# Triangular block inverse: transposed factor obtained by transposing the updated one on the tensor engine, with PSUM evacuation moved to the scalar engine

A Trainium2 kernel in raw Bass, reviewed for correctness before it was run.

## The reference

~~~python
import math
import jax, jax.numpy as jnp
from jax import lax
import numpy as np
D_MODEL = 1024
BATCH = 1
SEQ = 512
DEPTH = 1
HEAD_DIM = 64
SB_HEADS = 8
SB_WIDTH = SB_HEADS * HEAD_DIM
RW_HEADS = 8
RW_WIDTH = RW_HEADS * HEAD_DIM
DECAY_LORA = 64
ICLR_LORA = 64
GATE_LORA = 160
N_BRANCHES = 2
SHIFT_WIDTH = 3 * RW_WIDTH + DECAY_LORA + ICLR_LORA + GATE_LORA
IN_COLS = 3 * SB_WIDTH + SHIFT_WIDTH + N_BRANCHES * D_MODEL
N_GROUPS = 4
EXPERTS_PER_GROUP = 8
N_EXPERTS = N_GROUPS * EXPERTS_PER_GROUP
TOP_K_IN_GROUP = 2
D_EXPERT = 512
Q_BLOCK = 128
NORM_EPS = 1e-6
GN_EPS = 64e-5
L2_EPS = 1e-12
kernel_name = 'hybrid_stickbreak_rwkv7_hmoe_block'
def rmsnorm(x, g):
    xf = x.astype(jnp.float32)
    inv = lax.rsqrt(jnp.mean(xf * xf, axis=-1, keepdims=True) + NORM_EPS)
    return (xf * inv).astype(x.dtype) * g
def stick_breaking_attention(q, k, v):
    seq_len = q.shape[2]
    scale = 1.0 / math.sqrt(q.shape[-1])
    outs = []
    for i in range(seq_len // Q_BLOCK):
        q0 = i * Q_BLOCK
        n_keys = q0 + Q_BLOCK
        qb = q[:, :, q0:n_keys].astype(jnp.float32)
        kb = k[:, :, :n_keys].astype(jnp.float32)
        vb = v[:, :, :n_keys].astype(jnp.float32)
        z = jnp.einsum('bhqd,bhkd->bhqk', qb, kb) * scale
        t_idx = q0 + jnp.arange(Q_BLOCK)[:, None]
        s_idx = jnp.arange(n_keys)[None, :]
        strict = s_idx < t_idx
        log_keep = jnp.where(strict, jax.nn.log_sigmoid(-z), 0.0)
        later = lax.cumsum(log_keep, axis=3, reverse=True) - log_keep
        att = jnp.where(strict, jnp.exp(jax.nn.log_sigmoid(z) + later), 0.0)
        outs.append(jnp.einsum('bhqk,bhkd->bhqd', att, vb).astype(v.dtype))
    return jnp.concatenate(outs, axis=2)
def token_shift(p, mu):
    prev = jnp.pad(p[:, :-1], ((0, 0), (1, 0), (0, 0)))
    return p + mu * (prev - p)
def rwkv7_time_mix(cols, shift_mu, w0, w_decay_up, a0, w_iclr_up, w_gate_up, k_k, k_a, r_k, lnx_w, lnx_b):
    b, s, _ = cols.shape
    xs = token_shift(cols, shift_mu)
    r, k, v, wd, ad, gd = jnp.split(
        xs, [RW_WIDTH, 2 * RW_WIDTH, 3 * RW_WIDTH, 3 * RW_WIDTH + DECAY_LORA,
             3 * RW_WIDTH + DECAY_LORA + ICLR_LORA], axis=-1)
    w = -jax.nn.softplus(-(w0 + jnp.tanh(wd) @ w_decay_up)) - 0.5
    decay = jnp.exp(-jnp.exp(w.astype(jnp.float32)))
    a = jax.nn.sigmoid(a0 + ad @ w_iclr_up)
    g = jax.nn.sigmoid(gd) @ w_gate_up
    kk = k * k_k
    k = k * (1.0 + (a - 1.0) * k_a)
    def heads(t):
        return t.astype(jnp.float32).reshape(b, s, RW_HEADS, HEAD_DIM)
    r_h, k_h, v_h, a_h, kk_h, dec_h = heads(r), heads(k), heads(v), heads(a), heads(kk), heads(decay)
    kk_h = kk_h / jnp.maximum(jnp.sqrt(jnp.sum(kk_h * kk_h, axis=-1, keepdims=True)), L2_EPS)
    vec_a = -kk_h
    vec_b = kk_h * a_h
    def step(state, inp):
        r_t, dec_t, k_t, v_t, a_t, b_t = inp
        sa = jnp.einsum('bhvk,bhk->bhv', state, a_t)
        state = (state * dec_t[:, :, None, :] + sa[..., None] * b_t[:, :, None, :]
                 + v_t[..., None] * k_t[:, :, None, :])
        return state, jnp.einsum('bhvk,bhk->bhv', state, r_t)
    tm = lambda t: jnp.moveaxis(t, 1, 0)
    state0 = jnp.zeros((b, RW_HEADS, HEAD_DIM, HEAD_DIM), jnp.float32)
    _, y = lax.scan(step, state0, (tm(r_h), tm(dec_h), tm(k_h), tm(v_h), tm(vec_a), tm(vec_b)))
    y = jnp.moveaxis(y, 0, 1)
    mean = jnp.mean(y, axis=-1, keepdims=True)
    var = jnp.mean(jnp.square(y - mean), axis=-1, keepdims=True)
    yn = ((y - mean) * lax.rsqrt(var + GN_EPS)).reshape(b, s, RW_WIDTH)
    yn = yn * lnx_w.astype(jnp.float32) + lnx_b.astype(jnp.float32)
    bonus = jnp.sum(r_h * k_h * r_k.astype(jnp.float32), axis=-1, keepdims=True) * v_h
    out = (yn + bonus.reshape(b, s, RW_WIDTH)) * g.astype(jnp.float32)
    return out.astype(cols.dtype)
def hybrid_mixer(h, w_in, gate_bias, shift_mu, w0, w_decay_up, a0, w_iclr_up, w_gate_up,
                 k_k, k_a, r_k, lnx_w, lnx_b, w_o_sb, w_o_rw, w_out):
    b, s, _ = h.shape
    p = h @ w_in
    q, k, v, rw_cols, gate_logits = jnp.split(
        p, [SB_WIDTH, 2 * SB_WIDTH, 3 * SB_WIDTH, 3 * SB_WIDTH + SHIFT_WIDTH], axis=-1)
    to_bhsd = lambda t: t.reshape(b, s, SB_HEADS, HEAD_DIM).transpose(0, 2, 1, 3)
    y_sb = stick_breaking_attention(to_bhsd(q), to_bhsd(k), to_bhsd(v))
    y_sb = y_sb.transpose(0, 2, 1, 3).reshape(b, s, SB_WIDTH)
    y_rw = rwkv7_time_mix(rw_cols, shift_mu, w0, w_decay_up, a0, w_iclr_up, w_gate_up,
                          k_k, k_a, r_k, lnx_w, lnx_b)
    gates = jax.nn.sigmoid(gate_logits + gate_bias)
    g_sb, g_rw = jnp.split(gates, 2, axis=-1)
    merged = g_sb * (y_sb @ w_o_sb) + g_rw * (y_rw @ w_o_rw)
    return merged @ w_out
def hierarchical_moe(h, w_group, w_router, w_up1, w_up3, w_down):
    b, s, d = h.shape
    t = h.reshape(b * s, d)
    n = t.shape[0]
    group_logits = (t @ w_group).astype(jnp.float32)
    group_prob = jax.nn.softmax(group_logits, axis=-1)
    group_sel = jnp.argmax(group_logits, axis=-1)
    group_w = jnp.max(group_prob, axis=-1, keepdims=True)
    expert_logits = (t @ w_router).astype(jnp.float32).reshape(n, N_GROUPS, EXPERTS_PER_GROUP)
    in_group = jnp.einsum('nge,ng->ne', expert_logits, jax.nn.one_hot(group_sel, N_GROUPS, dtype=jnp.float32))
    top_p, top_i = lax.top_k(jax.nn.softmax(in_group, axis=-1), TOP_K_IN_GROUP)
    top_p = top_p / jnp.sum(top_p, axis=-1, keepdims=True)
    expert_ids = group_sel[:, None] * EXPERTS_PER_GROUP + top_i
    combine = jnp.sum(jax.nn.one_hot(expert_ids, N_EXPERTS, dtype=jnp.float32)
                      * (group_w * top_p)[..., None], axis=1).astype(t.dtype)
    y = jnp.zeros_like(t)
    for e in range(N_EXPERTS):
        hid = jax.nn.silu(t @ w_up1[e]) * (t @ w_up3[e])
        y = y + combine[:, e:e + 1] * (hid @ w_down[e])
    return y.reshape(b, s, d)
def setup_inputs(seed: int = 0) -> dict:
    key = jax.random.key(seed)
    ks = jax.random.split(key, 32)
    f32 = jnp.float32
    L = DEPTH
    def nrm(k, shape, scale):
        return jax.random.normal(k, shape, f32) * scale
    return {
        'x': nrm(ks[0], (BATCH, SEQ, D_MODEL), 1.0),
        'c': nrm(ks[1], (BATCH, D_MODEL), 1.0),
        'w_mod': nrm(ks[2], (L, D_MODEL, 6 * D_MODEL), 0.5 * D_MODEL ** -0.5),
        'b_mod': nrm(ks[3], (L, 6 * D_MODEL), 0.01),
        'norm_gains': 1.0 + nrm(ks[4], (L, 4, D_MODEL), 0.02),
        'w_in': nrm(ks[5], (L, D_MODEL, IN_COLS), D_MODEL ** -0.5),
        'gate_bias': nrm(ks[6], (L, N_BRANCHES * D_MODEL), 0.01),
        'shift_mu': jax.random.uniform(ks[7], (L, SHIFT_WIDTH), f32),
        'w0': nrm(ks[8], (L, RW_WIDTH), 0.5),
        'w_decay_up': nrm(ks[9], (L, DECAY_LORA, RW_WIDTH), 0.5 * DECAY_LORA ** -0.5),
        'a0': nrm(ks[10], (L, RW_WIDTH), 0.1),
        'w_iclr_up': nrm(ks[11], (L, ICLR_LORA, RW_WIDTH), ICLR_LORA ** -0.5),
        'w_gate_up': nrm(ks[12], (L, GATE_LORA, RW_WIDTH), GATE_LORA ** -0.5),
        'k_k': 0.85 + nrm(ks[13], (L, RW_WIDTH), 0.05),
        'k_a': 1.0 + nrm(ks[14], (L, RW_WIDTH), 0.05),
        'r_k': nrm(ks[15], (L, RW_HEADS, HEAD_DIM), 0.1),
        'lnx_w': 1.0 + nrm(ks[16], (L, RW_WIDTH), 0.02),
        'lnx_b': nrm(ks[17], (L, RW_WIDTH), 0.01),
        'w_o_sb': nrm(ks[18], (L, SB_WIDTH, D_MODEL), SB_WIDTH ** -0.5),
        'w_o_rw': nrm(ks[19], (L, RW_WIDTH, D_MODEL), RW_WIDTH ** -0.5),
        'w_out': nrm(ks[20], (L, D_MODEL, D_MODEL), D_MODEL ** -0.5),
        'w_group': nrm(ks[21], (L, D_MODEL, N_GROUPS), D_MODEL ** -0.5),
        'w_router': nrm(ks[22], (L, D_MODEL, N_EXPERTS), D_MODEL ** -0.5),
        'w_up1': nrm(ks[23], (L, N_EXPERTS, D_MODEL, D_EXPERT), D_MODEL ** -0.5),
        'w_up3': nrm(ks[24], (L, N_EXPERTS, D_MODEL, D_EXPERT), D_MODEL ** -0.5),
        'w_down': nrm(ks[25], (L, N_EXPERTS, D_EXPERT, D_MODEL), D_EXPERT ** -0.5),
    }
def reference(x, c, w_mod, b_mod, norm_gains, w_in, gate_bias, shift_mu, w0, w_decay_up, a0,
              w_iclr_up, w_gate_up, k_k, k_a, r_k, lnx_w, lnx_b, w_o_sb, w_o_rw, w_out,
              w_group, w_router, w_up1, w_up3, w_down):
    for l in range(DEPTH):
        mod = jax.nn.silu(c) @ w_mod[l] + b_mod[l]
        sh1, sc1, gt1, sh2, sc2, gt2 = [m[:, None, :] for m in jnp.split(mod, 6, axis=-1)]
        h = rmsnorm(x, norm_gains[l, 0]) * (1.0 + sc1) + sh1
        y = hybrid_mixer(h, w_in[l], gate_bias[l], shift_mu[l], w0[l], w_decay_up[l], a0[l],
                         w_iclr_up[l], w_gate_up[l], k_k[l], k_a[l], r_k[l], lnx_w[l], lnx_b[l],
                         w_o_sb[l], w_o_rw[l], w_out[l])
        x = x + gt1 * rmsnorm(y, norm_gains[l, 1])
        h = rmsnorm(x, norm_gains[l, 2]) * (1.0 + sc2) + sh2
        y = hierarchical_moe(h, w_group[l], w_router[l], w_up1[l], w_up3[l], w_down[l])
        x = x + gt2 * rmsnorm(y, norm_gains[l, 3])
    return x
_drawn_inputs = setup_inputs
def setup_inputs(seed=0):
    import zlib
    import numpy as np
    out = dict(_drawn_inputs(seed))
    spreads = {}
    factors = {'gate_bias': 7.372, 'k_k': 4.407, 'lnx_w': 3.122, 'lnx_b': 8.0}
    for name, (base, spread) in spreads.items():
        noise = np.random.default_rng([zlib.crc32(name.encode()), seed]).standard_normal(out[name].shape)
        drawn = base * np.exp(spread * noise) if base else spread * noise
        out[name] = __import__('jax').numpy.asarray(drawn.astype(out[name].dtype))
    for name, factor in factors.items():
        out[name] = (out[name] * factor).astype(out[name].dtype)
    return out
~~~

## The kernel before

This version passed the check below.

Parts that the change does not touch are left out, as marked.

~~~python
from contextlib import ExitStack
import numpy as np
import concourse.bass as bass
from concourse import mybir
F32 = mybir.dt.float32
F32R = mybir.dt.float32r
I32 = mybir.dt.int32
ALU = mybir.AluOpType
ACT = mybir.ActivationFunctionType
AX = mybir.AxisListType.X
P = 128
T = 512
D = 1024
KD = D // P
NT = T // P
W = 512
FT = W // P
HD = 64
NH = 8
C = 64
NCH = T // C
E = 32
EG = 8
NG = 4
CAP = 64
NSET = 3
LOOPED = 30
MAXO = 18
LAST = LOOPED + MAXO
MAXB = LAST + E - LOOPED
NOWHERE = 4096
DECAY = float(np.exp(-0.5))
BIG = 1e30
COL_Q, COL_K, COL_V = 0, W, 2 * W
COL_RW = 3 * W
COL_LORA = COL_RW + 3 * W
N_LORA = 288
COL_GATE = COL_LORA + N_LORA
OFF = [0, 512, 1024, 896]
WID = [T - P * j for j in range(NT)]
ZW = 1280
# ... lines 42 to 44 left out
CONST = {}
# ... lines 46 to 49 left out
NCONST = _at
NEARLY = CONST["ntri"][0]
_rows = [("mu", 15), ("w0", 4), ("a0", 4), ("kk", 4), ("ka", 4), ("rk", 4), ("lnw", 4), ("lnb", 4), ("gb", 16),
         ("bl", 32), ("gl", 24)]
NROW = sum(w for _, w in _rows)
_pw = _rows + [("c", 8), ("bmod", 16), ("g0", 8), ("silc", 8), ("omka", 4), ("A1", 8), ("SH1", 8), ("ss", 16), ("rs", 16),
               ("modc", 32)]
PAR = {}
# ... lines 58 to 61 left out
NPAR = _at
# ... lines 63 to 91 left out
def build(nc, x, c, w_mod, b_mod, gains, w_in, gate_bias, shift_mu, w0, w_decay_up, a0, w_iclr_up, w_gate_up,
# ... lines 93 to 95 left out
    with ctx:
        def sb(name, shape, dt=F32):
            return ctx.enter_context(nc.sbuf_tensor(name, shape, dt))
        def sem(name):
            return ctx.enter_context(nc.semaphore(name))
        h2_dram = nc.dram_tensor("h2_rows", [T, D], F32, kind="Internal").ap()
        mod_dram = nc.dram_tensor("late_rows", [4, D], F32, kind="Internal").ap()
# ... lines 103 to 105 left out
        with (nc.sbuf_tensor("results", [P, D], F32R) as yo, nc.sbuf_tensor("key_rows", [P, 2, T], F32) as key_rows,
              nc.sbuf_tensor("key_diagonals", [P, 2, NT, P], F32) as key_diag):
            pass
        with nc.sbuf_tensor("h2_tiles", [P, 2, D], F32) as h2tok:
            pass
        h_lo_first = sb("h_lower_first", [P, 6, T], F32R)
        with (nc.sbuf_tensor("w_upper", [P, 3, KD, P], F32R) as w_hi, nc.sbuf_tensor("h_lower_last", [P, 2, T], F32R) as h_lo_last,
              nc.sbuf_tensor("w_lower1", [P, 4096], F32R) as w_lo1, nc.sbuf_tensor("w_lower2", [P, 4096], F32R) as w_lo2,
              nc.sbuf_tensor("between0", [P, 6 * 2048], F32), nc.sbuf_tensor("wo1_lower", [P, KD, T], F32R) as wo1_lower,
              nc.sbuf_tensor("between1", [P, 7 * 2048], F32), nc.sbuf_tensor("h_upper", [P, KD, T], F32R) as h_hi):
            pass
        with nc.sbuf_tensor("m_lower", [P, KD, T], F32R) as m_lower:
            pass
        with (nc.sbuf_tensor("over0", [P, 4096], F32), nc.sbuf_tensor("wo0_lower", [P, KD, 512], F32R) as wo0_lower,
              nc.sbuf_tensor("over1", [P, 4096 + 1024], F32), nc.sbuf_tensor("m_upper0", [P, 2, 512], F32R) as m_upper0,
              nc.sbuf_tensor("beside_rows", [P, 2048], F32), nc.sbuf_tensor("m_upper2", [P, 4, 512], F32R) as m_upper2,
              nc.sbuf_tensor("over2", [P, 6 * 2048], F32), nc.sbuf_tensor("wo0_upper0", [P, 4, 512], F32R) as wo0_upper0,
              nc.sbuf_tensor("over3", [P, 2048], F32), nc.sbuf_tensor("wo0_upper1", [P, 4, 512], F32R) as wo0_upper1,
              nc.sbuf_tensor("over4", [P, 2048], F32), nc.sbuf_tensor("m_upper1", [P, 2, 512], F32R) as m_upper1,
              nc.sbuf_tensor("over5", [P, 3072], F32), nc.sbuf_tensor("wo1_upper", [P, KD, 512], F32R) as wo1_upper):
            pass
        with (nc.sbuf_tensor("on0", [P, 3 * 4096 + 2048], F32), nc.sbuf_tensor("orw_upper0", [P, 2, D], F32R) as orw_upper0,
              nc.sbuf_tensor("on1", [P, 6 * 2048], F32), nc.sbuf_tensor("orw_upper1", [P, 2, D], F32R) as orw_upper1,
              nc.sbuf_tensor("on2", [P, 2048], F32), nc.sbuf_tensor("y_lower", [P, FT, T], F32R) as y_lo,
              nc.sbuf_tensor("on3", [P, 3 * 2048], F32), nc.sbuf_tensor("orw_lower1", [P, 2, D], F32R) as orw_lower1):
            pass
        ring = sb("ring", [P, 3, 4096])
        with nc.sbuf_tensor("under_gates", [P, 2 * 2048], F32), nc.sbuf_tensor("gate_upper", [P, 2, KD, P], F32R) as gate_hi:
            pass
        with nc.sbuf_tensor("below", [P, 10 * 2048], F32), nc.sbuf_tensor("sp_parts", [P, 4, ZW], F32R) as sp_parts:
            pass
        with nc.sbuf_tensor("under_back", [P, 12 * 2048 + 512], F32), nc.sbuf_tensor("back", [P, NSET, T], F32R) as back:
# ... lines 138 to 142 left out
        PC = sb("PC", [P, FT * NCH])
        ST = sb("ST", [P, 2, FT * HD])
        SDZ = sb("SDZ", [P, 2, FT * HD])
# ... lines 146 to 152 left out
        ps = ctx.enter_context(nc.psum_tensor("ps", [P, 8, 512], F32))
# ... lines 154 to 171 left out
        s_B, s_Kd, s_bonus = 3, 7, 5
        s_MT, s_X, s_XT, s_Mak, s_Mrb, s_Mrk, s_W = 10, 11, 12, 14, 3, 7, 6
        s_H, s_y, s_y2 = 6, 10, 12
        s_orw = (11, 14)
        s_rows, s_x1 = 0, 3
        wlo = S(s_ka)[:, 0:3 * W].rearrange("p (a n) -> p a n", a=3)
        AR = S(s_AR, 2).rearrange("p (f c a t) -> p f c a t", f=FT, c=NCH, a=2)
        lora = S(s_lora, 1).rearrange("p (a t) -> p a t", a=4)
        tok = {i: arena[:, i, :].rearrange("p (c f d) -> p c f d", c=NCH, f=FT) for i in (s_Vt, s_Bt, s_Kt, s_H)}
        chk = {i: arena[:, i, :].rearrange("p (f c t) -> p f c t", f=FT, c=NCH)
               for i in (s_MT, s_X, s_XT, s_Mak, s_Mrb, s_Mrk, s_W, s_B, s_Kd)}
        eb = S(s_scr, 3)
        e_buf, l_buf = ([eb[:, ZW * i:ZW * i + ZW] for i in (j, j + 1)] for j in (0, 2))
# ... lines 185 to 265 left out
        N_RW = len(proj_tiles)
        proj_tiles += [(name, P * f, P) for name in ("AQ", "AK") for f in range(FT)]
        N_UNITS = len(proj_tiles) + KD // 2
# ... lines 269 to 275 left out
        z_done, log_ready, sp_ready, sp_masked, cum_done, att_ready, att_masked, av_all, ysb_ready = (
            sem(n) for n in ("z_done", "log_ready", "sp_ready", "sp_masked", "cum_done", "att_ready",
                             "att_masked", "av_all", "ysb_ready"))
        gram_done, gram_evac, invw_done, invw_evac, invx_done, invx_evac, invt_done, invt_evac = (sem(n) for n in (
            "gram_done", "gram_evac", "invw_done", "invw_evac", "invx_done", "invx_evac", "invt_done", "invt_evac"))
        hp_done, hp_evac, zc_done, zc_evac, sa_done, sa_evac, st_done, st_evac, yc_done, yc_evac = (sem(n) for n in (
            "hp_done", "hp_evac", "zc_done", "zc_evac", "sa_done", "sa_evac", "st_done", "st_evac", "yc_done", "yc_evac"))
# ... lines 283 to 306 left out
        UP_BANK, DOWN_BANK = 2, 3
        BACK_BANK, FIN_BANK = (4, 6, 4, 6), (4, 6, 0, 2)
        SUMMED_BY_PE = (0, 3)
# ... lines 310 to 312 left out
        N_SMALL = 1
        FILL_ATT = 5
        X_BANK = (0, 1, 2, 3, 4, 3, 5, 6)
        LATE_BANK = (2, 3, 4, 5, 2, 3, 2, 3)
        GRAM_FILL = (1, 2)
        GR_PART = 6
        GN_BANK = (0, 1, 6, 7, 4, 5, 6, 7)
        HP_BANK = (0, 1, 6, 7)
# ... lines 321 to 328 left out
        EARLY = (0, 2, 1, 3)
# ... lines 330 to 351 left out
        GATE_HALVES = 2 * KD
        N_GATED = N_UNITS + KD
        W_ROUNDED, W_SPLIT, H_SPLIT, H_ROUNDED = N_UNITS + GATE_HALVES, N_GATED + GATE_HALVES + FT, KD // 2 + FT, KD + 1 + FT
# ... lines 355 to 614 left out
        def _(act):
# ... lines 616 to 620 left out
            A = nc.scalar.activation
# ... lines 622 to 743 left out
                log_term(2 * p + 1)
                if p >= 1:
                    values_out(p - 1)
                round_term(2 * p)
                gate_out(2 * p)
                round_term(2 * p + 1)
                weights_out(2 * p)
                weights_out(2 * p + 1)
                gate_out(2 * p + 1)
            values_out(NH // 2 - 1)
            eyeb = K("eye").rearrange("p (o t) -> p o t", o=1).broadcast_to((P, FT * NCH, C))
            for place in (s_X, s_W):
                A(S(place).rearrange("p (g t) -> p g t", t=C), eyeb, ACT.Copy).then_inc(eye_copied, 1)
            act.wait_ge(gs_evac, KD)
            A(merged[:, 0:6, :], merged[:, 0:6, :], ACT.Sigmoid).then_inc(gs_ready, 1)
            act.wait_ge(dve_chunk, 8)
            A(h_kept[:, :, :], h_lo_last[:, :, :].bitcast(F32), ACT.Copy).then_inc(h_rounded, 1)
            act.wait_ge(h_rounded, KD + 1)
            A(merged[:, 6:KD, :], gates_last[:, :, :], ACT.Sigmoid).then_inc(gs_ready, 1)
            def by_parity(a):
                return a.rearrange("p (c h) t -> p h c t", h=2)
            def w_out_of_psum(n):
                act.wait_ge(invw_done, n + 1)
                if n >= FT:
                    act.wait_ge(invt_done, n - FT + 1)
                else:
                    act.wait_ge(invt_swap, n + 1)
                A(by_parity(chk[s_W][:, n % FT]), ps[:, 0:2, 0:256].rearrange("p h (c t) -> p h c t", t=C),
                  ACT.Copy).then_inc(invw_evac, 1)
            def swap_halves(f):
                act.wait_ge(gram_evac, 3 * f + 1)
                turned = lambda i, a: by_parity(chk[i][a:a + HD, f])[:, 1 - f % 2]
                A(turned(s_XT, HD), turned(s_W, 0), ACT.Copy)
                A(turned(s_XT, 0), turned(s_W, HD), ACT.Copy).then_inc(invt_swap, 1)
            def output_evac(n):
                act.wait_ge(mix_done, KD + n + 1)
                if n >= 2:
                    act.wait_ge(sb_gated, n - 1)
                A(osb[:, n % 2, :], ps[:, 2 + n % 2, :], ACT.Copy).then_inc(osb_evac, 1)
            swap_halves(0)
            swap_halves(1)
            output_evac(0)
            swap_halves(2)
            output_evac(1)
            swap_halves(3)
            output_evac(2)
            for n in range(5 * FT):
                w_out_of_psum(n)
                if n % FT == FT - 1:
                    output_evac(n // FT + 3)
            def gate_upper(i):
                n = i // 2
                hi, lo, whole_ = gate_half(i)
                if i % 4 == 0:
                    arrived(act, f"GR{n // 2}")
                if i % 2 == 0 and n >= 2:
                    act.wait_ge(mix_done, 2 * KD + n - 1)
                A(hi, whole_, ACT.Copy).then_inc(w_rounded, 1)
            gate_upper(0)
            gate_upper(1)
            for b in range(4):
                act.wait_ge(hp_done, 2 * (b // 2) + 2)
                for f0 in range(2):
                    first = 4 * (b // 2) + (b + f0) % 2
                    A(tok[s_H][:, first:first + 3:2, f0::2, :],
                      ps[:, HP_BANK[b], :].rearrange("p (c f d) -> p c f d", c=2, f=FT)[:, :, f0::2, :],
                      ACT.Copy).then_inc(hp_evac, 1)
            act.wait_ge(modc_turned, 1)
            A(shift_row, ps[:, 3, P:P + NG + E], ACT.Copy)
            link(A(prow[0:32, :], ps[0:32, 3, 0:P], ACT.Copy))
            act.dma_start(mod_dram.rearrange("m (f p) -> (m f) p", p=P), prow[0:32, :]).then_inc(rows_moved, 16)
            gate_upper(2)
            gate_upper(3)
# ... lines 817 to 924 left out
            for t in range(NT):
# ... lines 926 to 932 left out
                A(V("rs", 12 + t), V("ss", 12 + t), ACT.Exp, scale=-0.5).then_inc(fin_rstd, 1)
        @block.vector
        def _(dve):
            links = [0]
# ... lines 937 to 940 left out
            TT, TS, STT, CP = (nc.vector.tensor_tensor, nc.vector.tensor_scalar, nc.vector.scalar_tensor_tensor,
                               nc.vector.tensor_copy)
            nc.vector.memset(prow[:, :], 0.0).then_inc(prow_zero, 1)
            link(nc.vector.memset(silp[:, :, :], 0.0))
            nc.vector.memset(raw[:, :, 0:1], 0.0)
            dve.wait_ge(act_link, 1)
            TT(silp[:, :, 0:1], V("silc").rearrange("p (k o) -> p k o", o=1), V("c").rearrange("p (k o) -> p k o", o=1),
# ... lines 948 to 953 left out
            def late_steps(j, ks):
# ... lines 955 to 963 left out
                if ks[-1] == KD - 1:
                    nc.vector.engine_nop().then_inc(dve_chunk, 1)
                    nc.vector.engine_nop().then_inc(lacc_ready, 1)
            def late_chunk(j):
                late_steps(j, range(KD))
# ... lines 969 to 1024 left out
            for f in range(FT):
                dve.wait_ge(pa_evac, 15 + f + 1)
                for cc in range(NCH):
                    sl = slice(C * cc, C * cc + C)
                    ins = nc.vector.tensor_tensor_scan(S4(s_cum)[:, f, sl], K("ones")[:, 0:C], S4(s_sig)[:, f, sl], 0.0,
                                                       ALU.mult, ALU.add)
            link(ins)
# ... lines 1032 to 1099 left out
            for j in range(NH):
# ... lines 1101 to 1103 left out
                dve.wait_ge(lcol_evac, j + 1)
                ins = nc.vector.tensor_reduce(modc[:, 4 * j:4 * j + 4].rearrange("p (q o) -> p q o", o=1), own[:, j % 4], AX, ALU.add)
            dve.wait_ge(av_all, NH)
            eyeb = K("eye").rearrange("p (o t) -> p o t", o=1).broadcast_to((P, FT * NCH, C))
            link(CP(P3(s_XT), eyeb))
            dve.wait_ge(eye_copied, 2)
            def mk(name, k=0):
                return K(name)[:, 64 * k:64 * k + 64].rearrange("p (o t) -> p o t", o=1).broadcast_to((P, NCH, C))
            def late_columns():
# ... lines 1113 to 1121 left out
            for f in range(FT):
                BA = psf[:, 0:1024].rearrange("p (c a t) -> p c a t", c=NCH, a=2)
                KA = psf[:, 3072:4096].rearrange("p (c a t) -> p c a t", c=NCH, a=2)
                MM = ps[:, 4 + f % 2, :].rearrange("p (c t) -> p c t", c=NCH)
                dve.wait_ge(gram_done, 3 * f + 1)
                TT(chk[s_MT][:, f], BA[:, :, 0, :], mk("strictU"), ALU.mult)
                nc.vector.copy_predicated(chk[s_XT][:, f, f % 2::2], mk("lvlU")[:, 0:NCH // 2].bitcast(I32), BA[:, f % 2::2, 0, :])
                nc.vector.copy_predicated(chk[s_W][:, f, 1 - f % 2::2], mk("lvlU")[:, 0:NCH // 2].bitcast(I32),
                                          BA[:, 1 - f % 2::2, 0, :])
                dve.wait_ge(gram_done, 3 * f + 2)
                TT(chk[s_Mrb][:, f], BA[:, :, 1, :], mk("inclU"), ALU.mult).then_inc(gram_evac, 1)
                nc.vector.copy_predicated(chk[s_X][:, f], mk("lvlL").bitcast(I32), MM).then_inc(gram_evac, 1)
                dve.wait_ge(gram_done, 3 * f + 3)
                if f == 2:
                    dve.wait_ge(gs_ready, 2)
                TT(chk[s_Mak][:, f], KA[:, :, 0, :], mk("strictU"), ALU.mult)
                TT(chk[s_Mrk][:, f], KA[:, :, 1, :], mk("inclU"), ALU.mult).then_inc(gram_evac, 1)
                if f == FT - 1:
                    late_columns()
            def mk4(name, k):
                return K(name)[:, 64 * k:64 * k + 64].rearrange("p (o u t) -> p o u t", o=1, u=1).broadcast_to((P, 2, NCH // 2, C))
            for n in range(5 * FT):
                k, f = n // FT + 1, n % FT
                if k < 5:
                    dve.wait_ge(invx_done, n + 1)
                    X_new = ps[:, 4:6, 0:256].rearrange("p h (c t) -> p h c t", t=C)
                    nc.vector.copy_predicated(chk[s_X][:, f].rearrange("p (c h) t -> p h c t", h=2), mk4("lvlL", k).bitcast(I32),
                                              X_new).then_inc(invx_evac, 1)
                dve.wait_ge(invt_done, n + 1)
                nc.vector.copy_predicated(chk[s_XT][:, f], mk("lvlU", k).bitcast(I32),
                                          ps[:, 6 + n % 2, :].rearrange("p (c t) -> p c t", c=NCH)).then_inc(invt_evac, 1)
            for i in range(2):
                hi, lo, whole_ = gate_half(i)
                dve.wait_ge(w_rounded, N_UNITS + i + 1)
                TT(lo, whole_, hi.bitcast(F32), ALU.subtract).then_inc(w_split, 1)
            PCv = PC[:, :].rearrange("p (f c) -> p f c", c=NCH)
            f4 = lambda a: a.rearrange("p (f v) -> p f v", f=FT)
            pairs = lambda a: a.rearrange("p (g b v) -> p g b v", b=2, v=HD)
            for cc in range(NCH):
                if cc == 0:
                    dve.wait_ge(hp_evac, 8)
                    CP(Zs[:, :], tok[s_H][:, 0, :, :].rearrange("p f v -> p (f v)")).then_inc(zc_evac, 1)
                else:
                    dve.wait_ge(zc_done, cc)
                    dve.wait_ge(sa_done, cc)
                    TT(pairs(Zs), ps[:, 4:6, 0:128].rearrange("p b (g v) -> p g b v", v=HD),
                       tok[s_H][:, cc, :, :].rearrange("p (g b) v -> p g b v", b=2), ALU.add).then_inc(zc_evac, 1)
                if cc < NCH - 1:
                    if cc == 0:
                        dve.wait_ge(st_done, 1)
                        CP(ST[:, 1, :], ps[:, 6, 0:256]).then_inc(st_evac, 1)
                    else:
                        dve.wait_ge(st_evac, cc)
                        pc1 = PCv[:, :, cc:cc + 1].broadcast_to((P, FT, HD))
                        link(TT(f4(SD[:, :]), f4(ST[:, cc % 2, :]), pc1, ALU.mult))
# ... lines 1177 to 1214 left out
            R = rview
# ... lines 1216 to 1221 left out
            def choose(t0):
                t1 = t0 + 2
                of = lambda a: a[:, t0:t1]
                def first_max(vals, n, mx, oh_, tmp, idx):
                    link(TT(of(tmp), of(vals), bc(of(mx), n), ALU.is_lt))
                    link(STT(of(tmp), of(tmp), 64.0, io[:, :, 0:n].broadcast_to((P, 2, n)), ALU.mult, ALU.add))
                    link(nc.vector.tensor_reduce(of(idx), of(tmp), AX, ALU.min))
                    link(TT(of(oh_), io[:, :, 0:n].broadcast_to((P, 2, n)), bc(of(idx), n), ALU.is_equal))
                link(nc.vector.tensor_reduce(of(gmax), of(gl), AX, ALU.max))
                TT(of(rt[:, 0:16].rearrange("p (t n) -> p t n", t=NT)), of(gl), bc(of(gmax), NG), ALU.subtract)
                first_max(gl, NG, gmax, ohg, tmg, i_g)
# ... lines 1233 to 1236 left out
                link(TT(spread(ml), spread(ml), og, ALU.add))
                link(nc.vector.tensor_reduce(of(m1), of(ml), AX, ALU.max))
                first_max(ml, E, m1, oh1, tme, i1)
                link(STT(of(ml), of(oh1), -2 * BIG, of(ml), ALU.mult, ALU.add))
                link(nc.vector.tensor_reduce(of(m2), of(ml), AX, ALU.max))
                first_max(ml, E, m2, oh2, tme, i2)
                link(TT(of(o1(rt[:, 32:36])), of(m2), of(m1), ALU.subtract))
# ... lines 1244 to 1279 left out
            link(TT(cmp7, cnt.rearrange("p (o e) -> p o e", o=1).broadcast_to((P, 7, E)),
                    K("m64")[:, 1:8].rearrange("p (m o) -> p m o", o=1).broadcast_to((P, 7, E)), ALU.is_gt))
            link(nc.vector.tensor_reduce(nov.rearrange("p (e o) -> p e o", o=1), cmp7.rearrange("p m e -> p e m"), AX, ALU.add))
            link(nc.vector.tensor_tensor_scan(ends, K("ones")[:, 0:E], nov, float(LOOPED), ALU.mult, ALU.add))
            link(TT(base, ends, nov, ALU.subtract))
            N2 = 2 * NT
# ... lines 1286 to 1288 left out
            link(TT(by_choice(tm12), rk_all.rearrange("p (o n) -> p o n", o=1).broadcast_to((P, 2, NT * E)),
                    by_choice(oh12), ALU.mult))
            link(nc.vector.tensor_reduce(o1(rk_), tm12, AX, ALU.add))
            TT(tm12, oh12, base.rearrange("p (o e) -> p o e", o=1).broadcast_to((P, N2, E)), ALU.mult).then_inc(factor_ready, 1)
            dve.wait_ge(factor_ready, 2)
            link(nc.vector.tensor_reduce(o1(bs_), tm12, AX, ALU.add))
            c7 = R(944, 7 * N2, N2)
            link(TT(c7, o1(rk_).broadcast_to((P, N2, 7)),
                    K("m64")[:, 1:8].rearrange("p (o m) -> p o m", o=1).broadcast_to((P, N2, 7)), ALU.is_ge))
            link(nc.vector.tensor_reduce(o1(q_), c7, AX, ALU.add))
            link(STT(blk_, bs_, -1.0, q_, ALU.add, ALU.add))
            link(TT(blk_, blk_, place, ALU.subtract))
# ... lines 1301 to 1321 left out
            def blocks_over():
# ... lines 1323 to 1325 left out
                over_e = rt[0:1, 260:260 + MAXO]
                link(nc.vector.tensor_reduce(over_e.rearrange("p (m o) -> p m o", o=1), ov[0:1], AX, ALU.add))
                link(TS(over_e, over_e, float(E - 1), None, ALU.min))
                link(CP(nblk_i[0:1, 2:2 + MAXO], over_e))
                lt6 = rt[0:1, 280:280 + MAXO // NSET]
                link(TT(lt6, K("blk18")[0:1, 0:MAXO:NSET], ends[0:1, E - 1:E].broadcast_to((1, MAXO // NSET)), ALU.is_lt))
                link(nc.vector.tensor_reduce(rt[0:1, 288:289], lt6, AX, ALU.add))
                link(CP(nblk_i[0:1, 1:2], rt[0:1, 288:289]))
                link(TS(nblk_i[0:1, 0:1], rt[0:1, 288:289], float(LOOPED // NSET), None, ALU.add))
                TS(nblk_i[0:1, 20:21], rt[0:1, 288:289], float(LOOPED // NSET - 1), None, ALU.add).then_inc(route_ready, 1)
            dve.wait_ge(gsum_ready, 1)
            gs = o1(rt[:, 64:68])
            link(nc.vector.tensor_reduce(gs, rt[:, 16:32].rearrange("p (t n) -> p t n", t=NT), AX, ALU.add))
            link(STT(rt[:, 68:72], rt[:, 36:40], 1.0, rt[:, 64:68], ALU.add, ALU.mult))
            link(nc.vector.reciprocal(routf[:, 0:4], rt[:, 68:72]))
            link(TT(routf[:, 4:8], routf[:, 0:4], rt[:, 36:40], ALU.mult))
            CP(slot_key, K("slot")[:, 0:NSET]).then_inc(back_step, 1)
# ... lines 1343 to 1366 left out
            def expert_dve(before, rows, weight, first=False, last=False):
# ... lines 1368 to 1388 left out
                if first:
# ... lines 1390 to 1392 left out
                    dve.wait_ge(zeroed, 2)
            nc.vector.reciprocal(std2, V("rs", 8, NT))
            ohw = selw.rearrange("p c t b -> p (c t) b")
            for i in range(N2):
# ... lines 1397 to 1435 left out
        def _(pe):
# ... lines 1437 to 1448 left out
            def mod_columns(i):
                pe.wait_ge(acc_ready, i + 1)
                row, half = EARLY[i] // 2, EARLY[i] % 2
                for k in range(4 * half, 4 * half + 4):
                    last = mm(ps[:, 7, KD * row + k:KD * row + k + 1], acc_e[:, row, P * k:P * k + P], K("ones")[:, 0:1],
                              start=True, stop=True, skip_group_check=True)
                return last
            def x_transpose_tile(k):
# ... lines 1457 to 1569 left out
            def scores(p):
                if p >= 1:
                    pe.wait_ge(att_ready, 2 * p)
                for j in (0, 1, 3, 2):
                    for a in (0, HD):
                        o = (1536 if a else 0) + OFF[j]
                        last = mm(psf[:, o:o + WID[j]], S4(s_ka)[a:a + HD, p, P * j:P * j + P],
                                  S4(s_q)[a:a + HD, p, P * j:T], start=(j != 3), stop=True, skip_group_check=True)
                last.then_inc(z_done, 1)
            def sums(h):
                pe.wait_ge(sp_split, h + 1)
                for j in range(NT):
                    for jj in range(j, NT):
                        o = 1536 * (h % 2) + OFF[j] + P * (jj - j)
                        for sp in (sp_hi[h % 2], sp_lo[h % 2]):
                            last = mm(psf[:, o:o + WID[jj]], tri_r[:, 0 if jj == j else 1, :],
                                      sp[:, OFF[jj]:OFF[jj] + WID[jj]], start=False, stop=True, skip_group_check=True)
                last.then_inc(cum_done, 1)
            def values(p):
                pe.wait_ge(gs_evac, 2 * p + 2)
                pe.wait_ge(att_masked, 2 * p + 2)
                for j in range(NT):
                    for a in (0, HD):
                        h = 2 * p + a // HD
                        last = mm(ps[a:a + HD, 6, P * j:T], S4(s_va)[:, j, HD * h:HD * h + HD],
                                  e_buf[h % 2][:, OFF[j]:OFF[j] + WID[j]], start=(j == 0), stop=(j == NT - 1),
                                  skip_group_check=True)
                last.then_inc(av_all, 2)
            def gate(branch, n, ks, bank):
# ... lines 1599 to 1662 left out
            for f in range(FT):
                def products(src, o):
                    for cc in range(NCH):
                        for a in (0, HD):
                            last = mm(psf[a:a + HD, o + P * cc:o + P * cc + P], chk[src][a:a + HD, f, cc, :],
                                      AR[a:a + HD, f, cc, :, :].rearrange("p a t -> p (a t)"), start=True, stop=True,
                                      skip_group_check=True)
                    last.then_inc(gram_done, 1)
                if f >= 1:
# ... lines 1672 to 1680 left out
                for cc in range(NCH):
                    for a in (0, HD):
                        last = mm(ps[a:a + HD, 4 + f % 2, C * cc:C * cc + C], AR[a:a + HD, f, cc, 0, :],
                                  chk[s_B][a:a + HD, f, cc, :], start=True, stop=True, skip_group_check=True)
                last.then_inc(gram_done, 1)
                if f >= 1:
# ... lines 1687 to 1689 left out
            for n in range(len(GRAM_FILL), 3):
                attention_output(n, range(FT))
            def other_half(f, cc, a):
                return a if (f + cc) % 2 == 0 else HD - a
            def w_product(n):
                k, f = n // FT + 1, n % FT
                if k > 1:
                    pe.wait_ge(invx_evac, n - FT + 1)
                if n >= 1:
                    pe.wait_ge(invw_evac, n)
                for cc in range(NCH):
                    for a in (0, HD):
                        o = other_half(f, cc, a)
                        last = mm(ps[o:o + HD, cc % 2, C * (cc // 2):C * (cc // 2) + C], chk[s_MT][a:a + HD, f, cc, :],
                                  chk[s_X][a:a + HD, f, cc, :], start=True, stop=True, skip_group_check=True)
                last.then_inc(invw_done, 1)
            def x_product(n):
                f = n % FT
                if n >= 1:
                    pe.wait_ge(invx_evac, n)
                for cc in range(NCH):
                    for a in (0, HD):
                        i = other_half(f, cc, a)
                        last = mm(ps[a:a + HD, 4 + cc % 2, C * (cc // 2):C * (cc // 2) + C], chk[s_XT][i:i + HD, f, cc, :],
                                  chk[s_W][i:i + HD, f, cc, :], start=True, stop=True, skip_group_check=True)
                last.then_inc(invx_done, 1)
            def xt_product(n):
                f = n % FT
                if n >= 2:
                    pe.wait_ge(invt_evac, n - 1)
                for cc in range(NCH):
                    for a in (0, HD):
                        last = mm(ps[a:a + HD, 6 + n % 2, C * cc:C * cc + C], chk[s_W][a:a + HD, f, cc, :],
                                  chk[s_XT][a:a + HD, f, cc, :], start=True, stop=True, skip_group_check=True)
                last.then_inc(invt_done, 1)
            for n in range(5 * FT + 1):
                if n < 5 * FT:
                    w_product(n)
                    attention_output(n // FT + 3, (n % FT,))
                if n >= 1:
                    pe.wait_ge(invw_evac, n)
                    pe.wait_ge(invt_swap, FT)
                    if n - 1 >= FT:
                        pe.wait_ge(invt_evac, n - FT)
                    if n - 1 < 4 * FT:
                        x_product(n - 1)
                    xt_product(n - 1)
            pe.wait_ge(invt_evac, 5 * FT)
            pe.wait_ge(osb_evac, KD)
            pe.wait_ge(modc_ready, 1)
            tr(ps[0:32, 3, 0:P], V("modc", 0, 32), ident)
            for k in range(KD):
                last = mm(ps[:, 3, P:P + NG + E], K("ones"), shift_wr[:, k, :], start=(k == 0), stop=(k == KD - 1),
                          skip_group_check=True)
            last.then_inc(modc_turned, 1)
            for cc in range(NCH):
                at = 256 * (cc % 4 // 2)
                for f in range(FT):
                    bank = HP_BANK[2 * (cc // 4) + (f + cc) % 2]
                    for a in (0, HD):
                        q = other_half(f, cc, a)
                        last = mm(ps[q:q + HD, bank, at + HD * f:at + HD * f + HD], chk[s_Mak][a:a + HD, f, cc, :],
                                  tok[s_Vt][a:a + HD, cc, f, :], start=True, stop=True, skip_group_check=True)
                if cc % 4 == 3:
                    last.then_inc(hp_done, 2)
            fa = [(f, a) for f2 in range(0, FT, 2) for a in (0, HD) for f in (f2, f2 + 1)]
            for cc in range(NCH):
                cur = ST[:, cc % 2, :]
                def gate_part(at):
                    n, k = divmod(GR_PART * cc + at, KD)
                    gate("GR", n, (k, k + 1), 2 + n % 2)
                gate_part(0)
                if cc:
                    pe.wait_ge(st_evac, cc)
                    for f, a in fa:
                        o = other_half(f, cc, a)
                        last = mm(ps[o:o + HD, 4 + f % 2, HD * (f // 2):HD * (f // 2) + HD], AR[a:a + HD, f, cc, 0, :],
                                  cur[a:a + HD, HD * f:HD * f + HD], start=True, stop=True, skip_group_check=True)
                    last.then_inc(zc_done, 1)
                gate_part(2)
                pe.wait_ge(zc_evac, cc + 1)
                for f, a in fa:
                    i = other_half(f, cc, a)
                    last = mm(ps[a:a + HD, 4 + f % 2, 256 + HD * (f // 2):256 + HD * (f // 2) + HD], chk[s_XT][i:i + HD, f, cc, :],
                              Zs[i:i + HD, HD * f:HD * f + HD], start=True, stop=True, skip_group_check=True)
                last.then_inc(sa_done, 1)
                gate_part(4)
# ... lines 1777 to 1783 left out
                for f in range(FT):
                    for step in range(3):
                        for a in (0, HD):
                            if step < 2 and cc < NCH - 1:
                                turn, rows_, cols = (tok[s_Bt], sa, slice(HD * f, HD * f + HD)) if step == 0 else (
                                    tok[s_Kt], tok[s_Vt][:, cc, f, :], slice(0, HD))
                                last = mm(ps[a:a + HD, 6, HD * f:HD * f + HD], turn[a:a + HD, cc, f, :], rows_[a:a + HD, cols],
                                          start=(step == 0), stop=(step == 1), skip_group_check=True)
                                if (f, step, a) == (FT - 1, 1, HD):
                                    last.then_inc(st_done, 1)
                            if step > 0 or cc:
                                turn, moved = ((cur[:, HD * f:HD * f + HD], AR[:, f, cc, 1, :]),
                                               (sa[:, HD * f:HD * f + HD], chk[s_Mrb][:, f, cc, :]),
                                               (tok[s_Vt][:, cc, f, :], chk[s_Mrk][:, f, cc, :]))[step]
                                last = mm(ps[HD - a:2 * HD - a, yb, HD * f:HD * f + HD], turn[a:a + HD], moved[a:a + HD],
                                          start=(step == (0 if cc else 1)), stop=(step == 2), skip_group_check=True)
                last.then_inc(yc_done, 1)
            pe.wait_ge(yc_evac, 2 * NCH)
# ... lines 1802 to 1835 left out
            def router_logits(t):
                pe.wait_ge(x1T_evac, t + 1 if t < NT - 1 else NT + 1)
                for k in range(KD):
                    last = mm(ps[:, 4 + t, 0:NG + E], x1T[:, t % 2, k, :], wr[:, k, :], start=(k == 0),
                              stop=(k == KD - 1), skip_group_check=True)
                last.then_inc(logit_done, 1)
            def output_products(half, t, k):
# ... lines 1843 to 1862 left out
            def idle_products(count):
                for _ in range(count):
                    mm(ps[:, 1, :], K("ones"), cst[:, 0:512], start=True, stop=True, skip_group_check=True)
            router_logits(NT - 2)
            transposes_x1(NT - 1)
# ... lines 1868 to 1871 left out
            def ranks(t0):
                pe.wait_ge(oh_ready, t0 // 2 + 1)
                mm(ps[:, 4, E * t0:E * (t0 + 2)], K("before"), oh[:, t0:t0 + 2, :], start=(t0 == 0), stop=False, skip_group_check=True)
                for q in (t0, t0 + 1):
                    last = mm(ps[:, 4, E * (q + 1):E * (NT + 1)].rearrange("p (t e) -> p t e", e=E), K("ones"),
                              oh[:, q:q + 1, :].broadcast_to((P, NT - q, E)), start=False, stop=(q == NT - 1), skip_group_check=True)
                return last
            ranks(0)
# ... lines 1880 to 1897 left out
            def turn_rows(u, count):
                pe.wait_ge(hrow_in[u], count * 16)
                pe.sem_inc(register_pass, 1)
                turned(u)
            def turned(u):
                hv = hrow[u].rearrange("p (q k) -> p k q", k=KD // 2)
                for k in range(KD // 2):
# ... lines 1905 to 1968 left out
            pe.wait_ge(rows_moved, 16 * 5 + 1)
            turned(0)
            def expert(u, turn, before, last=False):
                expert_up(u, turn, before)
# ... lines 1973 to 2006 left out
_INS = ['x', 'c', 'w_mod', 'b_mod', 'norm_gains', 'w_in', 'gate_bias', 'shift_mu', 'w0', 'w_decay_up', 'a0',
        'w_iclr_up', 'w_gate_up', 'k_k', 'k_a', 'r_k', 'lnx_w', 'lnx_b', 'w_o_sb', 'w_o_rw', 'w_out',
        'w_group', 'w_router', 'w_up1', 'w_up3', 'w_down']
def kernel(**inputs):
# ... lines 2011 to 2014 left out
    for name in _INS:
        a = np.ascontiguousarray(inputs[name])
        arrays[f"in_{name}"] = a
        args.append(nc.dram_tensor(f"in_{name}", a.shape, mybir.dt.from_np(a.dtype), kind="ExternalInput").ap())
    arrays["in_consts"] = constants()
    args.append(nc.dram_tensor("in_consts", (P, NCONST), F32, kind="ExternalInput").ap())
    args.append(nc.dram_tensor("out_0", (1, T, D), F32, kind="ExternalOutput").ap())
# ... lines 2022 to 2025 left out
~~~

## The change

The doubling inverse keeps a factor X and its transpose XT, and until now both were updated at each of the first four levels by a product and a masked copy on the vector engine. For the first four levels this version computes only the X product. It then forms XT by multiplying the updated X with an identity on the tensor engine, and the scalar engine copies the whole result into XT. The vector engine is left with one masked copy per step. The last level, where only XT is needed, keeps the direct XT product and its masked copy.

~~~diff
--- before.py
+++ after.py
@@ -764,13 +764,17 @@
                 return a.rearrange("p (c h) t -> p h c t", h=2)
             def w_out_of_psum(n):
                 act.wait_ge(invw_done, n + 1)
                 if n >= FT:
-                    act.wait_ge(invt_done, n - FT + 1)
+                    act.wait_ge(invx_done, n - FT + 1)
                 else:
                     act.wait_ge(invt_swap, n + 1)
                 A(by_parity(chk[s_W][:, n % FT]), ps[:, 0:2, 0:256].rearrange("p h (c t) -> p h c t", t=C),
                   ACT.Copy).then_inc(invw_evac, 1)
+            def turned_out_of_psum(n):
+                act.wait_ge(invt_done, n + 1)
+                A(by_parity(chk[s_XT][:, n % FT]), ps[:, 6:8, 0:256].rearrange("p h (c t) -> p h c t", t=C),
+                  ACT.Copy).then_inc(invt_evac, 1)
             def swap_halves(f):
                 act.wait_ge(gram_evac, 3 * f + 1)
                 turned = lambda i, a: by_parity(chk[i][a:a + HD, f])[:, 1 - f % 2]
                 A(turned(s_XT, HD), turned(s_W, 0), ACT.Copy)
@@ -788,8 +792,10 @@
             swap_halves(3)
             output_evac(2)
             for n in range(5 * FT):
                 w_out_of_psum(n)
+                if 0 <= n - 2 < 4 * FT:
+                    turned_out_of_psum(n - 2)
                 if n % FT == FT - 1:
                     output_evac(n // FT + 3)
             def gate_upper(i):
                 n = i // 2
@@ -1146,11 +1152,12 @@
                     dve.wait_ge(invx_done, n + 1)
                     X_new = ps[:, 4:6, 0:256].rearrange("p h (c t) -> p h c t", t=C)
                     nc.vector.copy_predicated(chk[s_X][:, f].rearrange("p (c h) t -> p h c t", h=2), mk4("lvlL", k).bitcast(I32),
                                               X_new).then_inc(invx_evac, 1)
-                dve.wait_ge(invt_done, n + 1)
-                nc.vector.copy_predicated(chk[s_XT][:, f], mk("lvlU", k).bitcast(I32),
-                                          ps[:, 6 + n % 2, :].rearrange("p (c t) -> p c t", c=NCH)).then_inc(invt_evac, 1)
+                else:
+                    dve.wait_ge(invt_done, n + 1)
+                    nc.vector.copy_predicated(chk[s_XT][:, f], mk("lvlU", k).bitcast(I32),
+                                              ps[:, 6 + n % 2, :].rearrange("p (c t) -> p c t", c=NCH)).then_inc(invt_evac, 1)
             for i in range(2):
                 hi, lo, whole_ = gate_half(i)
                 dve.wait_ge(w_rounded, N_UNITS + i + 1)
                 TT(lo, whole_, hi.bitcast(F32), ALU.subtract).then_inc(w_split, 1)
@@ -1712,8 +1719,19 @@
                         i = other_half(f, cc, a)
                         last = mm(ps[a:a + HD, 4 + cc % 2, C * (cc // 2):C * (cc // 2) + C], chk[s_XT][i:i + HD, f, cc, :],
                                   chk[s_W][i:i + HD, f, cc, :], start=True, stop=True, skip_group_check=True)
                 last.then_inc(invx_done, 1)
+            def turned(n):
+                f = n % FT
+                pe.wait_ge(invx_evac, n + 1)
+                if n >= 1:
+                    pe.wait_ge(invt_evac, n)
+                for cc in range(NCH):
+                    for a in (0, HD):
+                        o = other_half(f, cc, a)
+                        last = mm(ps[o:o + HD, 6 + cc % 2, C * (cc // 2):C * (cc // 2) + C], chk[s_X][a:a + HD, f, cc, :],
+                                  K("eye")[a:a + HD, :], start=True, stop=True, skip_group_check=True)
+                last.then_inc(invt_done, 1)
             def xt_product(n):
                 f = n % FT
                 if n >= 2:
                     pe.wait_ge(invt_evac, n - 1)
@@ -1732,9 +1750,12 @@
                     if n - 1 >= FT:
                         pe.wait_ge(invt_evac, n - FT)
                     if n - 1 < 4 * FT:
                         x_product(n - 1)
-                    xt_product(n - 1)
+                    else:
+                        xt_product(n - 1)
+                if 0 <= n - 2 < 4 * FT:
+                    turned(n - 2)
             pe.wait_ge(invt_evac, 5 * FT)
             pe.wait_ge(osb_evac, KD)
             pe.wait_ge(modc_ready, 1)
             tr(ps[0:32, 3, 0:P], V("modc", 0, 32), ident)
~~~

## The check

The check is the build for the chip, then a run in the instruction-level simulator with its race detector on. The run must end, and the outputs must be finite and agree with the reference within bounds. The ways it can end:

A. it passes
B. a data race: two accesses to the same memory (SBUF, PSUM or DRAM) that nothing orders, a PSUM bank conflict among them
C. a semaphore race: a wait that different increments can meet, or an increment or clear that is not ordered with a wait and can change what the wait sees
D. deadlock or hang: instructions wait on each other for ever, whether the build finds the cycle, the simulator stops, or the run times out
E. NaN or inf turns up in an output or on the way
F. wrong values: finite, but they differ from the reference by more than the check allows
G. a read of memory that was never written or still holds another tile's data, or an access out of bounds
H. the build refuses the kernel: no space, an operand or instruction that the hardware rules do not allow, or a check of the builder such as low-precision accumulation
I. the chip stops the program with an error

## The review, before the run

Constants: FT = 4 and NCH = 8, so there are 20 steps. Steps 0..15 use `x_product` and `turned`; steps 16..19 use `xt_product`.

**Algebra and layout (safe).** `turned` computes X^T·I. `K("eye")` is 64 columns wide and initialises X, W and XT on all 128 partitions, so `K("eye")[a:a+HD, :]` is a 64×64 identity. X and XT start as the identity and are filled through `lvlL` and `lvlU`, so a full copy may replace the masked one. The output goes to half `other_half`, bank `6 + cc % 2`, column `C * (cc // 2)`. This is what `by_parity(chk[s_XT][:, n % FT])` reads from `ps[:, 6:8, 0:256]`. Within one `turned` call, each bank keeps one pairing of row half and output half.

**W reuse (safe).** `w_out_of_psum(n)` now waits `invx_done, n - FT + 1`. In levels 1..4 only `x_product` reads W, so this is enough. The slot shared by `s_W` and `s_H` is rewritten only after `invt_evac, 5 * FT`.

**X reuse (safe).** `turned(m)` waits `invx_evac, m + 1`. The vector engine next writes that X after `invx_done >= m + 5`, which the tensor engine issues later than `turned(m)`.

**XT in levels 1..4 (safe).** `x_product(m)` runs after `invt_evac >= m - 3`. The scalar engine writes XT only after `turned(m)`, which itself waits on the evacuation of `x_product(m)`.

**Name reuse (safe).** The later `def turned(u)` replaces the new function only after its loop has run.

**Deadlock (none found).** The scalar engine's `turned_out_of_psum(n - 2)` lags `w_out_of_psum(n)` by two steps, matching the tensor engine. `invt_evac` still totals 16 + 4 = 20.

**The seam between levels 4 and 5 (least trusted).** `invt_done` is a plain count, and both consumers assume increment m+1 belongs to step m. The tensor engine issues the step n-1 product first and `turned(n - 2)` after it:

- n = 16: `x_product(15)`, then `turned(14)`; `invt_done` = 15.
- n = 17: n-1 = 16 takes the `else` branch, so `xt_product(16)` runs; `invt_done` = 16. Then `turned(15)` runs; `invt_done` = 17.

The last two are swapped relative to the count. The scalar engine's `turned_out_of_psum(15)` waits `invt_done >= 16`, which `xt_product(16)` satisfies. It then reads banks 6 and 7, columns 0:256.

At the same time `turned(15)` may write those banks. Its waits are `invx_evac >= 16` and `invt_evac >= 15`. The second is already met by the evacuation of `turned(14)`, because `xt_product(16)` needed it too. Nothing orders the scalar read against these tensor writes, so this is an unordered PSUM access in the same banks and partitions. The Trainium skill's PSUM page calls such an overlap of two engines in one bank and quadrant a collision.

More damage follows:

- `xt_product(16)` fills all 512 columns of bank 6. `turned(15)` overwrites columns 0:256 before the vector engine's step 16, which waits `invt_done >= 17`, has read them.
- `turned(15)` starts in bank 6 with swapped halves directly behind `xt_product(16)`, with no evacuation wait between them that covers the first.
- Scalar and vector reads of bank 6 may overlap.
- XT of f = 3 can receive the wrong block, and XT of f = 0 loses part of its last level.

`invt_evac` also becomes ambiguous. Its 16th and 17th increments come from the scalar copy of step 15 and the vector copy of step 16, and neither is ordered against the other. `xt_product(17)` waits for 16, which either can meet. This comes later in time than the bank 6/7 overlap, which begins as soon as `xt_product(16)` completes.

Without a race detector, the result would be wrong values. With it on, the scalar read against the `turned(15)` writes should be reported first.

Chances: A 3, B 80, C 8, D 2, E 1, F 4, G 1, H 1, I 0.

Forecast: B.

## The result

The version failed with a data race.

~~~text
PsumBankConflict: PSUM bank conflict (core 0): PE WRITE(ps) and the earlier PE WRITE(ps) both use PSUM bank 6, partitions 64-95, and nothing orders them: the earlier instruction is PE instruction #2296 and engine PE is only synchronized with PE instructions through #2263. PSUM collision: two Tensor Engine matmuls from different row tiles (stationary operands at SBUF partitions 64 and 0, tiling mode 64x64) write the same PSUM bank quadrant (partitions 64-127 and 64-127) without ordering. The PE array runs different row tiles of one tiling mode concurrently; on trn2 this is NRT error 1004 (PSUM_COLLISION) at 4 or more fp32 columns per matmul and silently wrong sums at 1-2 columns. Order the two with a semaphore wait, or put them on different banks. (neuron-cc's scheduler fences such pairs, in a pass concourse does not run; Tile serializes the accesses to each PSUM bank.)
Prior Instruction I-5623 :  PE Matmult out=[dt.float32@ps_set+265664:[[4096, 64], [1, 64]]] in=[dt.float32@arena_set+2253248:[[34816, 64], [1, 64]], dt.float32@arena_set+2240960:[[34816, 64], [1, 64]]] start_tensor_calc=True stop_tensor_calc=True tile_size=(64, 64) tile_position=(64, 64)  update:S[invt_done]++1
Current Instruction I-5626 :  PE Matmult wait:S[invt_evac]>=15 out=[dt.float32@ps_set+265216:[[4096, 64], [1, 64]]] in=[dt.float32@cst_set+900:[[1835, 64], [1, 64]], dt.float32@arena_set+24064:[[34816, 64], [1, 64]]] start_tensor_calc=True stop_tensor_calc=True tile_size=(64, 64) tile_position=(0, 64) 
~~~

## The repair

A later version passed the same check. Against the failing version:

~~~diff
--- before.py
+++ after.py
@@ -1150,19 +1150,19 @@
                 k, f = n // FT + 1, n % FT
                 if k < 5:
                     dve.wait_ge(invx_done, n + 1)
                     X_new = ps[:, 4:6, 0:256].rearrange("p h (c t) -> p h c t", t=C)
                     nc.vector.copy_predicated(chk[s_X][:, f].rearrange("p (c h) t -> p h c t", h=2), mk4("lvlL", k).bitcast(I32),
                                               X_new).then_inc(invx_evac, 1)
                 else:
                     dve.wait_ge(invt_done, n + 1)
                     nc.vector.copy_predicated(chk[s_XT][:, f], mk("lvlU", k).bitcast(I32),
-                                              ps[:, 6 + n % 2, :].rearrange("p (c t) -> p c t", c=NCH)).then_inc(invt_evac, 1)
+                                              ps[:, 4 + n % 2, :].rearrange("p (c t) -> p c t", c=NCH)).then_inc(invt_evac, 1)
             for i in range(2):
                 hi, lo, whole_ = gate_half(i)
                 dve.wait_ge(w_rounded, N_UNITS + i + 1)
                 TT(lo, whole_, hi.bitcast(F32), ALU.subtract).then_inc(w_split, 1)
             PCv = PC[:, :].rearrange("p (f c) -> p f c", c=NCH)
             f4 = lambda a: a.rearrange("p (f v) -> p f v", f=FT)
             pairs = lambda a: a.rearrange("p (g b v) -> p g b v", b=2, v=HD)
             for cc in range(NCH):
                 if cc == 0:
@@ -1727,40 +1727,41 @@
                     pe.wait_ge(invt_evac, n)
                 for cc in range(NCH):
                     for a in (0, HD):
                         o = other_half(f, cc, a)
                         last = mm(ps[o:o + HD, 6 + cc % 2, C * (cc // 2):C * (cc // 2) + C], chk[s_X][a:a + HD, f, cc, :],
                                   K("eye")[a:a + HD, :], start=True, stop=True, skip_group_check=True)
                 last.then_inc(invt_done, 1)
             def xt_product(n):
                 f = n % FT
-                if n >= 2:
-                    pe.wait_ge(invt_evac, n - 1)
+                pe.wait_ge(*((invx_evac, 4 * FT) if n < 4 * FT + 2 else (invt_evac, n - 1)))
                 for cc in range(NCH):
                     for a in (0, HD):
-                        last = mm(ps[a:a + HD, 6 + n % 2, C * cc:C * cc + C], chk[s_W][a:a + HD, f, cc, :],
+                        last = mm(ps[a:a + HD, 4 + n % 2, C * cc:C * cc + C], chk[s_W][a:a + HD, f, cc, :],
                                   chk[s_XT][a:a + HD, f, cc, :], start=True, stop=True, skip_group_check=True)
                 last.then_inc(invt_done, 1)
             for n in range(5 * FT + 1):
                 if n < 5 * FT:
                     w_product(n)
                     attention_output(n // FT + 3, (n % FT,))
                 if n >= 1:
                     pe.wait_ge(invw_evac, n)
                     pe.wait_ge(invt_swap, FT)
                     if n - 1 >= FT:
                         pe.wait_ge(invt_evac, n - FT)
                     if n - 1 < 4 * FT:
                         x_product(n - 1)
+                        if n >= 2:
+                            turned(n - 2)
                     else:
+                        if n - 2 < 4 * FT:
+                            turned(n - 2)
                         xt_product(n - 1)
-                if 0 <= n - 2 < 4 * FT:
-                    turned(n - 2)
             pe.wait_ge(invt_evac, 5 * FT)
             pe.wait_ge(osb_evac, KD)
             pe.wait_ge(modc_ready, 1)
             tr(ps[0:32, 3, 0:P], V("modc", 0, 32), ident)
             for k in range(KD):
                 last = mm(ps[:, 3, P:P + NG + E], K("ones"), shift_wr[:, k, :], start=(k == 0), stop=(k == KD - 1),
                           skip_group_check=True)
             last.then_inc(modc_turned, 1)
             for cc in range(NCH):
~~~

## Which parts matter

Each of these was run through the same check:

- only the part of the repair at lines 1159 to 1159 (from `ps[:, 6 + n % 2, :].rearrange("p (c t) -> p c t", c=NCH)).then_inc(inv`) of the failing version: failed with a data race, as before
- only the part of the repair at lines 1736 to 1740 (from `if n >= 2:`) of the failing version: failed with a data race ("PsumBankConflict: PSUM bank conflict (core 0): Activation READ(ps) and the earlier PE WRITE(ps) both use PSUM bank 6, partitions 0-31, and nothing orders them: the earlier instruction is PE instruction #2310 and engine Activation is only synchronized with PE instructions through #2296. Two engines may not access one 2048-byte PSUM bank within the same 32-partition quadrant at the same time, reads included and whether or not their bytes overlap (here partitions 0-63 on PE and 0-127 on Activation): the bank is one single-ported RAM per partition and the ha")
- only the part of the repair at lines 1754 to 1757 (from `else:`) of the failing version: failed with a data race, as before
- the repair without its part at lines 1159 to 1159 (from `ps[:, 6 + n % 2, :].rearrange("p (c t) -> p c t", c=NCH)).then_inc(inv`) of the failing version: failed with a data race ("PsumBankConflict: PSUM bank conflict (core 0): DVE READ(ps) and the earlier Activation READ(ps) both use PSUM bank 6, partitions 0-31, and nothing orders them: the earlier instruction is Activation instruction #242 and engine DVE is only synchronized with Activation instructions through #240. Two engines may not access one 2048-byte PSUM bank within the same 32-partition quadrant at the same time, reads included and whether or not their bytes overlap (here partitions 0-127 on Activation and 0-127 on DVE): the bank is one single-ported RAM per partition a")
- the repair without its part at lines 1736 to 1740 (from `if n >= 2:`) of the failing version: failed with a data race, as before
- the repair without its part at lines 1754 to 1757 (from `else:`) of the failing version: failed with a data race ("PsumBankConflict: PSUM bank conflict (core 0): Activation READ(ps) and the earlier PE WRITE(ps) both use PSUM bank 6, partitions 0-31, and nothing orders them: the earlier instruction is PE instruction #2310 and engine Activation is only synchronized with PE instructions through #2296. Two engines may not access one 2048-byte PSUM bank within the same 32-partition quadrant at the same time, reads included and whether or not their bytes overlap (here partitions 0-63 on PE and 0-127 on Activation): the bank is one single-ported RAM per partition and the ha")

## Why

**The fault.** In the tensor engine's loop, trip n issues the step n-1 X or XT product before `turned(n - 2)`, which comes last. At the seam between levels 4 and 5, `xt_product(16)` and `turned(15)` share bank 6 with no wait between them that covers the first. Trip n = 17 takes the `else` branch:

- `xt_product(16)` writes `ps[a:a + HD, 6 + n % 2, ...]`, which is bank 6, all 512 columns. Its wait is `invt_evac >= 15`.
- `turned(15)` then writes banks 6 and 7. Its waits are `invx_evac >= 16` and `invt_evac >= 15`. The second was already met for `xt_product(16)`. The 15th evacuation covers only the tensor work up to `turned(14)`.

**The printed addresses identify both instructions.** A PSUM row holds 4096 elements, so partition 64 starts at 262144.

- I-5623: 265664 - 262144 = 3520, which is bank 6 (3072) plus 448, so cc = 7. Its stationary operand is at 2240960 - 64·34816 = 12736, which is slot 6 (`s_W`, 2048 per slot) plus 448, so f = 0. This is the last product of `xt_product(16)`, row half 64 to output half 64.
- I-5626: 265216 - 262144 = 3072, bank 6 column 0. Its stationary operand is at 24064 = 11·2048 + 3·512, which is `s_X` with f = 3, cc = 0. With f + cc odd, `other_half` gives 64. This is the first product of `turned(15)`, row half 0 to output half 64, and it carries the wait `invt_evac>=15`.

Different row tiles write one bank and one half, unordered.

**A second fault at the same seam.** `invt_done` reaches 16 with `xt_product(16)` and 17 with `turned(15)`. The scalar engine's `turned_out_of_psum(15)` waits for 16 and is released too early. The run of lines 1736 to 1740 alone shows this. The Activation read is synchronized only through #2296, and the earlier write is #2310. #2296 is the number the first report gives to I-5623. Counting on from it, the fourteenth product of `turned(15)` is cc = 6, a = 64, giving bank 6, partitions 0-63, as the message says.

**The repair.** It has three parts, and the runs show that each one is needed.

- Lines 1736 to 1740 move the product to banks 4 and 5 and change its wait. Without them the check fails as before. Even with the calls reordered, `xt_product(16)` would still wait only for 15 and follow `turned(15)` into bank 6.
- Lines 1754 to 1757 put `turned(15)` ahead of `xt_product(16)`, so increment 16 belongs to step 15. Only trip 17 changes order. Without them the Activation read conflict appears.
- Line 1159 makes the vector engine read where the product now lands. Without it, vector and scalar reads meet in bank 6, and the vector engine would also be reading the wrong bank.

Alone, none of the three passes. Together they cure the fault: bank 6 is no longer shared between the two kinds of product, and the counts match the steps. Banks 4 and 5 are free because `invx_evac` at 16 means `x_product(15)` has been read.

**Not settled.** Lines 1736 to 1740 hold both the bank change and the new wait, and no run separates them. By the code, `turned(15)` has already waited for `invx_evac` 16. The new wait also stops `xt_product(17)` from waiting for `invt_evac` 16, which either the scalar copy of step 15 or the vector copy of step 16 could meet. Whether the old wait would have failed is not run. The runs marked "as before" print no message. No run shows output values.

## On a chip

Yes, it would do harm: the PSUM page says that two tensor-engine writes from different row tiles of one tiling mode into one bank and quadrant raise error 1004 at 4 or more columns, and these write 64; nothing in the code keeps the two from overlapping in time. By the code, the data would also suffer, since `turned(15)` overwrites columns 0:256 of bank 6 before the vector engine, which waits for `invt_done` 17, reads them, and the scalar engine may copy before `turned(15)` has written.

## The review in hindsight

The review named the right letter and the right place. The deciding step was writing out trips 16 and 17 with the value of `invt_done` after each call, and noticing that the second wait of `turned(15)` was "already met by the evacuation of `turned(14)`".

One detail was off. The review said "the scalar read against the `turned(15)` writes should be reported first". The first report was the pair it listed under further damage: `turned(15)` starting in bank 6 "with swapped halves directly behind `xt_product(16)`". Both calls sit back to back in the tensor engine's stream with no wait between them that covers the first. The first product of `turned(15)` therefore conflicts before its later ones can meet the scalar read.

The scalar read conflict it predicted is real. It appears once the product has left bank 6, in the runs of lines 1736 to 1740 alone and of the repair without lines 1754 to 1757. The review's clash of scalar and vector reads in bank 6 also appears, in the run without line 1159. Its point about `invt_evac` being met by either of two copies is neither confirmed nor refuted by any run.

## What to carry to other kernels

When a software pipeline switches from one kind of step to another, write out the trips at the switch. Check that the k-th increment of each shared semaphore still belongs to step k for every consumer. Check also whether two tensor-engine products that follow each other into one PSUM bank use different row halves for the same output half. Program order alone does not count there: check that a wait or an explicit drain covers the earlier product, or that the two use different banks.
